# A change to a kernel

A Trainium2 kernel in raw Bass for eight cores. Each change is traced through the code before it is run; then its result is given, and at the end why.

## The inputs

From the reference program:

~~~python
D_MODEL = 1024
BATCH = 8
SEQ = 4096
DEPTH = 1
HEAD_DIM = 64
MIX_WIDTH = D_MODEL
ATTN_WIDTH = MIX_WIDTH // 2
SGU_WIDTH = MIX_WIDTH - ATTN_WIDTH
N_Q_HEADS = ATTN_WIDTH // HEAD_DIM
N_KV_HEADS = 2
Q_PER_KV = N_Q_HEADS // N_KV_HEADS
KV_WIDTH = N_KV_HEADS * HEAD_DIM
N_SGU_HEADS = 8
SGU_HEAD_DIM = SGU_WIDTH // N_SGU_HEADS
WINDOW = 128
BLOCK = 128
CHUNK = 128
NORM_EPS = 1e-5
NEG_INF = -1e30
SPLIT_SIZES = (ATTN_WIDTH, KV_WIDTH, KV_WIDTH, ATTN_WIDTH, SGU_WIDTH, SGU_WIDTH, SGU_WIDTH)
IN_WIDTH = sum(SPLIT_SIZES)
kernel_name = "hybrid_swa_sink_gmlp_parallel_heads"
def setup_inputs(seed: int = 0) -> dict:
    key = jax.random.key(seed)
    ks = jax.random.split(key, 12)
    f32 = jnp.float32
    x = jax.random.normal(ks[0], (BATCH, SEQ, D_MODEL), f32)
    norm_g = 1.0 + 0.02 * jax.random.normal(ks[1], (DEPTH, D_MODEL), f32)
    w_in = jax.random.normal(ks[2], (DEPTH, D_MODEL, IN_WIDTH), f32) * D_MODEL ** -0.5
    b_in = 0.02 * jax.random.normal(ks[3], (DEPTH, IN_WIDTH), f32)
    attn_sinks = 0.5 * jax.random.normal(ks[4], (DEPTH, N_Q_HEADS), f32)
    sgu_ln_g = 1.0 + 0.02 * jax.random.normal(ks[5], (DEPTH, SGU_WIDTH), f32)
    sgu_ln_b = 0.02 * jax.random.normal(ks[6], (DEPTH, SGU_WIDTH), f32)
    sgu_w = jax.random.normal(ks[7], (DEPTH, N_SGU_HEADS, CHUNK, CHUNK), f32) * CHUNK ** -0.5
    sgu_b = 1.0 + 0.02 * jax.random.normal(ks[8], (DEPTH, N_SGU_HEADS, CHUNK), f32)
    w_out = jax.random.normal(ks[9], (DEPTH, MIX_WIDTH, D_MODEL), f32) * MIX_WIDTH ** -0.5
    b_out = 0.02 * jax.random.normal(ks[10], (DEPTH, D_MODEL), f32)
    final_norm_g = 1.0 + 0.02 * jax.random.normal(ks[11], (D_MODEL,), f32)
    return {"x": x, "norm_g": norm_g, "w_in": w_in, "b_in": b_in,
            "attn_sinks": attn_sinks, "sgu_ln_g": sgu_ln_g, "sgu_ln_b": sgu_ln_b,
            "sgu_w": sgu_w, "sgu_b": sgu_b, "w_out": w_out, "b_out": b_out,
            "final_norm_g": final_norm_g}
~~~

## The kernel

This version passes the check below. Parts that the changes do not touch are left out, as marked.

~~~python
from contextlib import ExitStack
import itertools
import numpy as np
import ml_dtypes
import concourse.bass as bass
import concourse.mybir as mybir
from concourse.bass_utils import run_bass_kernel_spmd
F32 = mybir.dt.float32
BF16 = mybir.dt.bfloat16
AF = mybir.ActivationFunctionType
ALU = mybir.AluOpType
D = 1024
T = 4096
NCORES = 8
NT = T // 128
NS = T // 512
EPS = 1e-5
NCB = 22
CB_U, CB_VS, CB_ZS, CB_ZA, CB_Q, CB_K, CB_V = 0, 4, 8, 12, 16, 20, 21
PA_G, PA_BIAS, PA_ID, PA_W = 0, 8, 30, 94
PB_SINK, PB_LNB, PB_LNG, PB_BV, PB_MK, PB_MC, PB_W = 0, 4, 8, 12, 140, 332, 396
BLK_X, BLK_Y, BLK_Z = (0, 3), (1, 4), (2, 5)
S_BANK, V_BANK = 0, 4
POOL_W = ()
X1_BEHIND = (15, 16, 17, 18)
STIR = (24, 4)
LAST_PARTS = (512, 384, 128)
def build_program():
    nc = bass.Bass("TRN2", target_bir_lowering=False)
    def din(name, shape, dt=F32):
        return nc.dram_tensor(name, list(shape), dt, kind="ExternalInput").ap()
# ... lines 32 to 41 left out
    out_d = nc.dram_tensor("out", [T, D], F32, kind="ExternalOutput").ap()
    wout_v = wout_d.rearrange("(k p) c -> k p c", p=128)
    def x_rows(n):
        return x_d[n * 128:(n + 1) * 128, :]
    def out_rows(n):
        return out_d[n * 128:(n + 1) * 128, :]
    with ExitStack() as es:
        def sb(name, shape, dt):
            return es.enter_context(nc.sbuf_tensor(name, list(shape), dt))
        def sem(name):
            return es.enter_context(nc.semaphore(name))
        w_all = sb("w_all", [128, NCB, 8, 128], BF16)
        w_out = sb("w_out_bf", [128, 8, D], BF16)
        xa = sb("xa", [128, 4, D], F32)
        xe = sb("xe", [128, 4, D], F32)
# ... lines 57 to 66 left out
        PT = sb("PT", [128, 2, 1536], BF16)
        ET = sb("ET", [128, 2, 1536], BF16)
        LR = sb("LR", [128, 2, 512], F32)
# ... lines 70 to 75 left out
        WT = sb("WT_bf", [128, 8, 128], BF16)
# ... lines 77 to 80 left out
        gf = sb("gf_sb", [128, D], F32)
        nh = sb("neghalf", [128, 4], F32)
        eps_t = sb("eps_t", [128, 1], F32)
        dmy = sb("dmy", [128, 32], F32)
        st_ss = sb("st_ss", [128, 2, 4], F32)
        st_ms = sb("st_ms", [128, 2, 4], F32)
# ... lines 87 to 91 left out
        st_fs = sb("st_fs", [128, 4], F32)
        st_fm = sb("st_fm", [128, 4], F32)
        st_fr = sb("st_fr", [128, 4], F32)
        pp = es.enter_context(nc.psum_tensor("pp", [128, 8, 512], F32))
        gcol = pa[:, PA_G:PA_G + 8]
        bias_fm = pa[:, PA_BIAS:PA_BIAS + NCB]
        ident = pa[:, PA_ID:PA_W].bitcast(BF16)
        sinks = pb[:, PB_SINK:PB_SINK + 4]
        lnb, lng = pb[:, PB_LNB:PB_LNB + 4], pb[:, PB_LNG:PB_LNG + 4]
        bv_bc = pb[:, PB_BV:PB_BV + 128]
        mask6, mask_c = pb[:, PB_MK:PB_MC].bitcast(BF16), pb[:, PB_MC:PB_W].bitcast(BF16)
        mix32 = mixT[:].bitcast(F32).rearrange("p a b c -> p (a b c)")
        last_x, last_y = sgt[:, 0, :], sgt[:, 1, 0:LAST_PARTS[-1]]
        stage_wT = LR[:].rearrange("p a (h t) -> p (a h) t", t=128)
        full = [sem(f"full{b}") for b in range(8)]
        done = [sem(f"done{b}") for b in range(8)]
        s_sc, s_pv, s_et, s_ln, s_er = sem("s_sc"), sem("s_pv"), sem("s_et"), sem("s_ln"), sem("s_er")
        s_mk, s_fd, s_za, s_ma, s_ms = sem("s_mk"), sem("s_fd"), sem("s_za"), sem("s_ma"), sem("s_ms")
        s_uz, s_gv, s_bn, s_mv, s_ve, s_lr, s_vl = (sem(n) for n in ("s_uz", "s_gv", "s_bn", "s_mv", "s_ve", "s_lr", "s_vl"))
        s_sqx, s_msx, s_rsx, s_xna, s_xnd = (sem(n) for n in ("s_sqx", "s_msx", "s_rsx", "s_xna", "s_xnd"))
        s_bo, s_sqo, s_fm, s_fr, s_y, s_yd, s_yl = (sem(n) for n in ("s_bo", "s_sqo", "s_fm", "s_fr", "s_y", "s_yd", "s_yl"))
        s_wd, s_wp, s_init, s_zero, s_WT, s_es, s_cm = (sem(n) for n in ("s_wd", "s_wp", "s_init", "s_zero", "s_WT", "s_es", "s_cm"))
        s_gfm, s_root, s_end, s_lasty, s_bl = sem("s_gfm"), sem("s_root"), sem("s_end"), sem("s_lasty"), sem("s_bl")
        d_xa = [sem(f"d_xa{i}") for i in range(4)]
        d_xe = [sem(f"d_xe{i}") for i in range(4)]
        d_mx = [sem(f"d_mx{i}") for i in range(4)]
        d_xt = [sem(f"d_xt{i}") for i in range(4)]
        d_wo = [sem(f"d_wo{i}") for i in range(8)]
        d_pa, d_pb, d_bvs, d_wT, d_bsB, d_bout, d_gf = (sem(n) for n in ("d_pa", "d_pb", "d_bvs", "d_wT", "d_bsB", "d_bout", "d_gf"))
        d_o = [sem(f"d_o{i}") for i in range(4)]
        d_end, d_end0 = [sem(f"d_end{i}") for i in range(1, 5)], sem("d_end0")
        at, used = {}, [0] * 8
        def bank(b):
            return pp[:, b, :]
        def stage(cb):
            i = cb % 8
            return xe[:, i, :] if i < 4 else mix32[:, (i - 4) * D:(i - 3) * D]
        def landed(cb):
            i = cb % 8
            return (d_xe[i] if i < 4 else d_mx[i - 4]), 16 * (cb // 8 + 1)
        def converted(cb):
            if cb in POOL_W:
                return s_wp, POOL_W.index(cb) + 1
            return s_wd, cb + 1 - sum(p < cb for p in POOL_W)
        def wide(st, tt):
            return xT[:, st % 2, :, tt * 128:(tt + 1) * 128]
        def kslot(n):
            return (n // 4 % 3) * 4 + n % 4
        def rsx_of(st, tt):
            return 4 * st + tt + 1 if st < 2 else 7 + st
        def blk(i):
            return slice(i * 256, (i + 1) * 256)
        def tensor(e):
            issued = {"scores": 0, "products": 0}
            def banks_free(banks):
                for b in banks:
                    if used[b]:
                        e.wait_ge(done[b], used[b])
            def take(name, b):
                used[b] += 1
                at[name] = (b, used[b])
                if used[b] > 1:
                    e.wait_ge(done[b], used[b] - 1)
                if b < V_BANK and issued["scores"]:
                    e.wait_ge(s_et, issued["scores"])
                if V_BANK <= b < V_BANK + 2 and issued["products"]:
                    e.wait_ge(s_ma, issued["products"])
            def stir(count):
                for _ in range(count):
                    e.matmul(bank(0), lhsT=zsT[:, 0, 0:128], rhs=zsT[:, 0, :], start=True, stop=True)
# ... lines 162 to 172 left out
            def need_w(cb):
                s, v = converted(cb)
                e.wait_ge(s, v)
            def need_xT(st, tt):
                if st < 2:
                    b, k = at["T", st, tt]
                    e.wait_ge(done[b], k)
                else:
                    e.wait_ge(d_xt[tt], 16 * (st - 1))
            def fm(name, st, cb, b):
                take((name, st), b)
                for k in range(8):
                    i = e.matmul(bank(b), lhsT=w_all[:, cb, k, :], rhs=xT[:, st % 2, k, :], start=(k == 0), stop=(k == 7))
                i.then_inc(full[b], 1)
# ... lines 187 to 208 left out
            def vs(st, tt, b):
                take((f"vs{tt}", st), b)
                for k in range(8):
                    i = e.matmul(bank(b), lhsT=wide(st, tt)[:, k, :], rhs=w_all[:, CB_VS:CB_VS + 4, k, :], start=(k == 0), stop=(k == 7))
                i.then_inc(full[b], 1)
            def values(st, b):
                take(("v", st), b)
                for tt in range(4):
                    for k in range(8):
                        i = e.matmul(bank(b)[:, tt * 128:(tt + 1) * 128], lhsT=wide(st, tt)[:, k, :], rhs=w_all[:, CB_V, k, :],
                                     start=(k == 0 and tt == 0), stop=(k == 7), skip_group_check=True)
                i.then_inc(full[b], 1)
            def scores(n):
                st, j = n // 4, n % 4
                if n:
                    e.wait_ge(s_et, n)
                banks_free(range(S_BANK, S_BANK + 4))
                issued["scores"] += 1
                if j == 0:
                    for name in ("q0", "q1", "q2", "q3", "k"):
                        b, k = at[name, st]
                        e.wait_ge(done[b], k)
                cur, prev = kslot(n), kslot(n - 1) if n else kslot(n)
                def quarter(i, g, slot, qh, keys, part):
                    r, q0 = slice(g * 64, (g + 1) * 64), j * 128 + qh * 64
                    return e.matmul(pp[part * 64:(part + 1) * 64, S_BANK + i // 3 * 2 + i % 3 // 2, i % 3 % 2 * 256:(i % 3 % 2 + 1) * 256],
                                    lhsT=kT[r, slot, keys * 64:(keys + 1) * 64], rhs=qT[r, st % 2, :, q0:q0 + 64],
                                    start=True, stop=True, skip_group_check=True)
                def kind_z(g):
                    quarter(BLK_Z[g], g, cur, 0, 0, 0)
                    return quarter(BLK_Z[g], g, prev, 1, 1, 1)
                def kind_x(g):
                    quarter(BLK_X[g], g, cur, 1, 0, 0)
                    return quarter(BLK_X[g], g, cur, 1, 1, 1)
                def kind_y(g):
                    quarter(BLK_Y[g], g, prev, 0, 0, 0)
                    return quarter(BLK_Y[g], g, prev, 0, 1, 1)
                kind_x(0), kind_x(1)
                kind_y(0), kind_y(1)
                kind_z(0)
                kind_z(1).then_inc(s_sc, 1)
            def products(n):
                p2, cur, prev = n % 2, kslot(n), kslot(n - 1)
                banks_free((V_BANK, V_BANK + 1))
                issued["products"] += 1
                if n == 0:
                    e.wait_ge(s_mk, 1)
                else:
                    e.wait_ge(s_fd, 2 * n)
                    e.wait_ge(s_ma, n)
                if n % 4 == 0:
                    b, k = at["v", n // 4]
                    e.wait_ge(done[b], k)
                def half(qh, what, g):
                    return pp[g * 64:(g + 1) * 64, V_BANK + qh, what * 256:(what + 1) * 256]
                def weights(what, slot, r, g):
                    return ones64[r, :] if what else v_r[r, slot, g * 64:(g + 1) * 64]
                for what in range(1 if n else 2):
                    for kh, slot in ((0, cur), (1, prev)) if n else ((0, cur),):
                        r = slice(kh * 64, (kh + 1) * 64)
                        for g in range(2):
                            e.matmul(half(kh, what, g), lhsT=weights(what, slot, r, g), rhs=PT[r, p2, blk(BLK_Z[g])], start=what == 0,
                                     stop=False, skip_group_check=True)
                for what in range(2):
                    for qh, where, slot in ((1, BLK_X, cur), (0, BLK_Y, prev)) if n else ((1, BLK_X, cur),):
                        for g in range(2):
                            i = e.matmul(half(qh, what, g), lhsT=weights(what, slot, slice(0, 128), g),
                                         rhs=(ET if what and n else PT)[:, p2, blk(where[g])],
                                         start=n == 0 and what == 0, stop=True, skip_group_check=True)
                i.then_inc(s_pv, 1)
            def mix(st, jj, b):
                take((f"mix{jj}", st), b)
                if jj == 0:
                    e.wait_ge(s_vl, 4 * st + 4)
                for pc in range(4):
                    for hh in range(2):
                        i = e.matmul(bank(b)[hh * 64:(hh + 1) * 64, pc * 128:(pc + 1) * 128], lhsT=vln[:, pc, (2 * jj + hh) * 64:(2 * jj + hh + 1) * 64],
                                     rhs=WT[:, 2 * jj + hh, :], start=(pc == 0), stop=True, skip_group_check=True)
                i.then_inc(full[b], 1)
# ... lines 288 to 306 left out
            def half_out(n, hf, b):
                out(n, hf, b, 512 * hf, 512)
# ... lines 309 to 443 left out
            half_out(o, 1, 6)
            half_out(o + 1, 0, 0)
            mix(st, 1, 7)
            half_out(o + 1, 1, 6)
            scores(n + 2)
            products(n + 1)
            mix(st, 2, 7)
            half_out(o + 2, 0, 6)
            half_out(o + 2, 1, 0)
            mix(st, 3, 7)
            half_out(o + 3, 0, 6)
            scores(n + 3)
            products(n + 2)
            half_out(o + 3, 1, 7)
            half_out(n, 0, 0)
            half_out(n, 1, 6)
            products(n + 3)
            half_out(n + 1, 0, 7)
            half_out(n + 1, 1, 1)
            half_out(n + 2, 0, 2)
            half_out(n + 2, 1, 3)
            out(n + 3, 0, 0, 0, 512)
            out(n + 3, 1, 7, 512, 384)
            out(n + 3, 2, 6, 896, 128)
        def scalar(e):
            warmed = itertools.count(1)
            def warm(func):
                c = next(warmed)
                e.activation(out=dmy[:, c:c + 1], in_=dmy[:, 0:1], func=func)
            squared = {"x": 0, "o": 0, "last": None}
            def into_junk(which):
                if squared["last"]:
                    e.wait_ge(s_sqx if squared["last"] == "x" else s_sqo, squared[squared["last"]])
                squared[which] += 1
                squared["last"] = which
            def square_x(st, tt):
                e.wait_ge(d_xa[tt], 16 * (st + 1))
                into_junk("x")
                e.activation(out=junk[:], in_=xa[:, tt, :], func=AF.Square, accum_out=st_ss[:, st % 2, tt:tt + 1]).then_inc(s_sqx, 1)
            def scale_x(tt):
                e.wait_ge(s_rsx, rsx_of(0, tt))
                if tt == 3:
                    b, k = at["T", 0, 0]
                    e.wait_ge(full[b], k)
                e.activation(out=xn[:, tt % 3, :], in_=xa[:, tt, :], func=AF.Copy, scale=st_rs[:, 0, tt:tt + 1]).then_inc(s_xna, 1)
            def copy_T(st, tt):
                b, k = at["T", st, tt]
                e.wait_ge(full[b], k)
                e.activation(out=wide(st, tt), in_=bank(b).bitcast(BF16).rearrange("p (c t) -> p c t", c=8), func=AF.Copy).then_inc(done[b], 1)
            def fm(name, st, cb, dst, func):
                b, k = at[name, st]
                e.wait_ge(full[b], k)
                e.activation(out=dst, in_=bank(b), func=func, bias=bias_fm[:, cb:cb + 1]).then_inc(done[b], 1)
            def q(st, c):
                fm(f"q{c}", st, CB_Q + c, qT[:, st % 2, c, :], AF.Identity)
            def k(st):
                ks = (st % 3) * 4
                fm("k", st, CB_K, kT[:, ks:ks + 4, :].rearrange("p a b -> p (a b)"), AF.Identity)
            def gelu_u(st, c):
                if st:
                    e.wait_ge(s_ms, 4 * (st - 1) + c + 1)
                fm(f"u{c}", st, CB_U + c, uT[:, c, :], AF.Gelu)
            def gelu_vs(st, tt):
                b, k = at[f"vs{tt}", st]
                e.wait_ge(done[b], k)
                vb = tt
                e.activation(out=vs_f[:, vb, :], in_=vs_f[:, vb, :], func=AF.Gelu).then_inc(s_gv, 1)
            def silu_zs(st, c):
                if st:
                    e.wait_ge(s_uz, 4 * (st - 1) + c + 1)
                fm(f"zs{c}", st, CB_ZS + c, zsT[:, c, :], AF.Silu)
            def silu_za(st, c):
                if st and c == 0:
                    e.wait_ge(s_za, 4 * st)
                fm(f"za{c}", st, CB_ZA + c, zaT[:, c, :], AF.Silu)
            def exp_s(n):
                e.wait_ge(s_sc, n + 1)
                if n > 1:
                    e.wait_ge(s_pv, n - 1)
                e.activation(out=ET[:, n % 2, :].rearrange("p (g b) -> p g b", g=2),
                             in_=pp[:, S_BANK:S_BANK + 4, :].rearrange("p (g a) b -> p g (a b)", g=2)[:, :, 0:768], func=AF.Exp,
                             scale=0.125).then_inc(s_et, 1)
            def inverse(n):
                lb = n % 2
                e.wait_ge(s_pv, n + 1)
                if n > 1:
                    e.wait_ge(s_ma, n - 1)
                for c in range(4):
                    i = e.activation(out=LR[:, lb, c * 128:(c + 1) * 128].rearrange("p (h q) -> p h q", h=2),
                                     in_=pp[:, V_BANK:V_BANK + 2, 256 + c * 64:256 + (c + 1) * 64], func=AF.Ln, bias=esink[:, c:c + 1])
                i.then_inc(s_ln, 1)
                e.wait_ge(s_ln, n + 1)
                e.activation(out=LR[:, lb, :], in_=LR[:, lb, :], func=AF.Exp, scale=-1.0).then_inc(s_er, 1)
            def square_o(n, buf):
                for hf in range(2):
                    b, k = at[f"o{hf}", n]
                    e.wait_ge(done[b], k)
                into_junk("o")
                e.activation(out=junk[:], in_=buf[:, n % 4, :], func=AF.Square, accum_out=st_fs[:, n % 4:n % 4 + 1]).then_inc(s_sqo, 1)
            e.dma_start(out=pa[:], in_=pa_d).then_inc(d_pa, 16)
            e.wait_ge(s_init, 1)
# ... lines 545 to 575 left out
            e.wait_ge(d_pb, 16)
            e.activation(out=esink[:], in_=sinks, func=AF.Exp).then_inc(s_es, 1)
            q(0, 2)
            q(0, 3)
# ... lines 580 to 620 left out
            for st in range(1, NS - 1):
# ... lines 622 to 650 left out
                exp_s(n + 4)
                inverse(n + 3)
                square_o(o + 2, xe)
                warm(AF.Gelu)
                gelu_u(x1, 0)
                square_o(o + 3, xe)
                gelu_u(x1, 1)
                gelu_vs(x1, 0)
                gelu_u(x1, 2)
                gelu_vs(x1, 1)
                gelu_u(x1, 3)
                gelu_vs(x1, 2)
                gelu_vs(x1, 3)
                warm(AF.Silu)
                silu_zs(x1, 0)
                silu_zs(x1, 1)
                if more:
                    square_x(st + 3, 0)
                silu_zs(x1, 2)
                if more:
                    square_x(st + 3, 1)
                silu_zs(x1, 3)
                if more:
                    square_x(st + 3, 2)
                silu_za(x1, 0)
                silu_za(x1, 1)
                if more:
                    square_x(st + 3, 3)
                silu_za(x1, 2)
                silu_za(x1, 3)
            st, o = NS - 1, 4 * (NS - 2)
            n = 4 * st
            warm(AF.Exp)
            exp_s(n + 1)
            inverse(n)
            square_o(o, xe)
            exp_s(n + 2)
            inverse(n + 1)
            square_o(o + 1, xe)
            exp_s(n + 3)
            inverse(n + 2)
            square_o(o + 2, xe)
            square_o(o + 3, xe)
            inverse(n + 3)
            square_o(n, xa)
            tail_scalar(e, square_o)
        def root(e, s, sq, bias):
            e.activation(out=st_fr[:, s:s + 1], in_=sq, func=AF.Ln, scale=1.0 / D, bias=bias).then_inc(s_root, 1)
            e.wait_ge(s_root, 1)
            e.activation(out=st_fr[:, s:s + 1], in_=st_fr[:, s:s + 1], func=AF.Exp, scale=-0.5).then_inc(s_root, 1)
        LAST = NT - 1
        def tail_scalar(e, square_o):
            square_o(NT - 3, xa)
            square_o(NT - 2, xa)
            par = LAST % 2
            e.wait_ge(s_sqo, NT - 1)
            for i, (c0, width) in enumerate(((0, 512), (512, 384))):
                b, k = at[f"o{i}", LAST]
                e.wait_ge(done[b], k)
                e.activation(out=junk[:, c0:c0 + width], in_=xa[:, 3, c0:c0 + width], func=AF.Square,
                             accum_out=st_ms[:, par, i:i + 1]).then_inc(s_sqo, 1)
            e.wait_ge(s_gfm, 1)
            e.wait_ge(s_fr, NT - 2)
            e.activation(out=xa[:, 1, :], in_=xa[:, 1, :], func=AF.Copy, scale=st_fr[:, 1:2]).then_inc(s_yl, 1)
            e.wait_ge(s_sqo, NT + 1)
            e.wait_ge(s_end, 2)
            root(e, 3, st_ms[:, par, 1:2], st_fm[:, 3:4])
            e.wait_ge(s_gfm, 2)
            e.wait_ge(s_root, 2)
            e.activation(out=last_x, in_=last_x, func=AF.Copy, scale=st_fr[:, 3:4]).then_inc(s_yl, 1)
            e.wait_ge(s_yl, 2)
            e.dma_start(out=out_rows(LAST)[:, 0:512], in_=last_x).then_inc(d_end0, 16)
        def vector(e):
            def convert(cb):
                s, v = landed(cb)
                e.wait_ge(s, v)
                e.tensor_tensor(out=w_all[:, cb, :, :], in0=stage(cb).rearrange("p (k c) -> p k c", k=8),
                                in1=gcol.unsqueeze(2).to_broadcast([128, 8, 128]), op=ALU.mult).then_inc(s_wd, 1)
            def scale_x(st, tt):
                e.wait_ge(s_rsx, rsx_of(st, tt))
                if st:
                    ot, ow = (st, 0) if tt == 3 else (st - 1, tt or 3)
                    if ot > 1:
                        e.wait_ge(d_xt[ow], 16 * (ot - 1))
                    else:
                        b, k = at["T", ot, ow]
                        e.wait_ge(full[b], k)
                e.tensor_scalar(out=xn[:, tt % 3, :], in0=xa[:, tt, :], scalar1=st_rs[:, st % 2, tt:tt + 1], scalar2=None,
                                op0=ALU.mult).then_inc(s_xnd, 1)
            def copy_T(st, tt):
                b, k = at["T", st, tt]
                e.wait_ge(full[b], k)
                e.tensor_copy(out=wide(st, tt), in_=bank(b).bitcast(BF16).rearrange("p (c t) -> p c t", c=8)).then_inc(done[b], 1)
            def q(st, c):
                b, k = at[f"q{c}", st]
                e.wait_ge(full[b], k)
                e.tensor_scalar(out=qT[:, st % 2, c, :], in0=bank(b), scalar1=bias_fm[:, CB_Q + c:CB_Q + c + 1], scalar2=None,
                                op0=ALU.add).then_inc(done[b], 1)
            def v(st):
                b, k = at["v", st]
                ks = (st % 3) * 4
                e.wait_ge(full[b], k)
                e.tensor_tensor(out=v_r[:, ks:ks + 4, :], in0=bank(b).rearrange("p (a c) -> p a c", a=4),
                                in1=bv_bc.unsqueeze(1).to_broadcast([128, 4, 128]), op=ALU.add).then_inc(done[b], 1)
            def vs_bias(st, tt):
                b, k = at[f"vs{tt}", st]
                e.wait_ge(full[b], k)
                if st:
                    e.wait_ge(s_vl, 4 * st + tt - 3)
                e.tensor_tensor(out=vs_f[:, tt, :], in0=bank(b), in1=bvs[:], op=ALU.add).then_inc(done[b], 1)
            def vs_stats(st, tt):
                t = 4 * st + tt
                e.wait_ge(s_gv, t + 1)
                e.bn_stats(out=st_bn[:, t % 4, :], in_=vs_f[:, t % 4, :]).then_inc(s_bn, 1)
            def vs_aggr(st, tt):
                t = 4 * st + tt
                e.wait_ge(s_bn, t + 1)
                e.bn_aggr(out=st_mv[:, t % 4, :], in_=st_bn[:, t % 4, :]).then_inc(s_mv, 1)
            def vs_norm(st, tt):
                t = 4 * st + tt
                if st and tt == 0:
                    b, k = at["mix3", st - 1]
                    e.wait_ge(full[b], k)
                e.wait_ge(s_lr, t + 1)
                e.tensor_scalar(out=vln[:, tt, :], in0=vs_f[:, t % 4, :], scalar1=st_mv[:, t % 4, 0:1], scalar2=st_lr[:, t % 4:t % 4 + 1],
                                op0=ALU.subtract, op1=ALU.mult).then_inc(s_vl, 1)
            def gate(st, c):
                b, k = at[f"u{c}", st]
                e.wait_ge(done[b], k)
                b, k = at[f"zs{c}", st]
                e.wait_ge(done[b], k)
                e.tensor_tensor(out=uT[:, c, :], in0=uT[:, c, :], in1=zsT[:, c, :], op=ALU.mult).then_inc(s_uz, 1)
            def mixed(st, jj):
                b, k = at[f"mix{jj}", st]
                t = 4 * st + jj
                e.wait_ge(full[b], k)
                if t > 1:
                    e.wait_ge(s_ms, t - 1)
                e.scalar_tensor_tensor(out=sgt[:, jj % 2, :].rearrange("p (c t) -> p c t", c=4), in0=bank(b).rearrange("p (c t) -> p c t", c=4),
                                       scalar=lng[:, jj:jj + 1], in1=Cmat[:, jj, :].unsqueeze(1).to_broadcast([128, 4, 128]),
                                       op0=ALU.mult, op1=ALU.add).then_inc(done[b], 1)
            def mask(n):
                e.wait_ge(s_et, n + 1)
                if n > 1:
                    e.wait_ge(s_pv, n - 1)
                to, of = (t[:, n % 2, :].rearrange("p (i c q) -> p i c q", i=6, c=4) for t in (PT, ET))
                m = mask6.rearrange("p (i q) -> p i q", i=6).unsqueeze(2).to_broadcast([128, 6, 4, 64])
                e.tensor_tensor(out=to, in0=of, in1=m, op=ALU.mult).then_inc(s_mk, 1)
            def fold(n):
                e.wait_ge(s_mk, n + 1)
                for rows, where in ((slice(64, 128), BLK_X), (slice(0, 64), BLK_Y)):
                    to, z = (t[rows, n % 2, :].rearrange("p (i q) -> p i q", i=6) for t in (ET, PT))
                    pick, rest = (slice(w[0], w[1] + 1, w[1] - w[0]) for w in (where, BLK_Z))
                    e.tensor_tensor(out=to[:, pick], in0=z[:, pick], in1=z[:, rest], op=ALU.add).then_inc(s_fd, 1)
            def gated(n):
                st, j, lb = n // 4, n % 4, n % 2
                e.wait_ge(s_za, n + 1)
                if st > 1 and j == 0:
                    b, k = at["o1", 4 * (st - 2) + 3]
                    e.wait_ge(full[b], k)
                e.tensor_tensor(out=mixT[:, st % 2, 0:4, j * 128:(j + 1) * 128].rearrange("p c (h q) -> p h c q", h=2),
                                in0=pp[:, V_BANK:V_BANK + 2, 0:256].rearrange("p h (c q) -> p h c q", c=4),
                                in1=LR[:, lb, :].rearrange("p (c h q) -> p h c q", c=4, h=2), op=ALU.mult).then_inc(s_ma, 1)
            def residual(n, hf, buf, c0, width):
                b, k = at[f"o{hf}", n]
                if hf == 0 and n < NT - 4:
                    e.wait_ge(s_bo, n + 1)
                elif hf == 0:
                    e.wait_ge(s_bl, n - NT + 5)
                e.wait_ge(full[b], k)
                e.tensor_tensor(out=buf[:, n % 4, c0:c0 + width], in0=bank(b)[:, 0:width], in1=buf[:, n % 4, c0:c0 + width],
                                op=ALU.add).then_inc(done[b], 1)
            def halves(n, hf):
                residual(n, hf, xe if n < NT - 4 else xa, 512 * hf, 512)
            def with_bias(n):
                if n < NT - 4:
                    e.wait_ge(d_xe[n % 4], 48 + 16 * (n // 4 + 1))
                    if n == 0:
                        e.wait_ge(d_bout, 16)
                    e.tensor_tensor(out=xe[:, n % 4, :], in0=xe[:, n % 4, :], in1=bout[:], op=ALU.add).then_inc(s_bo, 1)
                else:
                    e.wait_ge(s_xnd, 3 + n - 4)
                    e.tensor_tensor(out=xa[:, n % 4, :], in0=xa[:, n % 4, :], in1=bout[:], op=ALU.add).then_inc(s_bl, 1)
            def normed(n):
                if n == 0:
                    e.wait_ge(d_gf, 16)
                e.wait_ge(s_fr, n + 1)
                e.scalar_tensor_tensor(out=xe[:, n % 4, :], in0=xe[:, n % 4, :], scalar=st_fr[:, n % 4:n % 4 + 1], in1=gf[:],
                                       op0=ALU.mult, op1=ALU.mult).then_inc(s_y, 1)
            def normed_last(n):
                e.wait_ge(s_fr, n + 1)
                e.scalar_tensor_tensor(out=xa[:, n % 4, :], in0=xa[:, n % 4, :], scalar=st_fr[:, n % 4:n % 4 + 1], in1=gf[:],
                                       op0=ALU.mult, op1=ALU.mult).then_inc(s_yd, 1)
            def gates(n):
                if n == 0:
                    for c in range(4):
                        b, k = at[f"za{c}", 0]
                        e.wait_ge(done[b], k)
                e.wait_ge(s_er, n + 1)
                e.tensor_tensor(out=LR[:, n % 2, :].rearrange("p (c q) -> p c q", c=4), in0=LR[:, n % 2, :].rearrange("p (c q) -> p c q", c=4),
                                in1=zaT[:, :, n * 128:(n + 1) * 128], op=ALU.mult).then_inc(s_za, 1)
            def WT_bf():
                e.wait_ge(d_wT, 16)
                e.wait_ge(d_pb, 16)
                e.tensor_tensor(out=WT[:], in0=stage_wT, in1=mask_c.unsqueeze(1).to_broadcast([128, 8, 128]), op=ALU.mult).then_inc(s_WT, 1)
            def Cmat_of():
                b, k = at["cmat"]
                e.wait_ge(d_bsB, 16)
                e.wait_ge(full[b], k)
                for jj in range(4):
                    i = e.scalar_tensor_tensor(out=Cmat[:, jj, :], in0=bank(b)[:, jj * 128:(jj + 1) * 128], scalar=lnb[:, jj:jj + 1],
                                               in1=Cmat[:, jj, :], op0=ALU.mult, op1=ALU.add)
                i.then_inc(done[b], 1)
            e.memset(zsT[:, 0, :], 0.0).then_inc(s_zero, 1)
            e.wait_ge(d_pa, 16)
# ... lines 866 to 955 left out
            gate(1, 3)
            with_bias(2)
            for st in range(1, NS - 1):
                n, o, x1 = 4 * st, 4 * (st - 1), st + 1
                def early(tt):
                    if st + 2 < NS:
                        scale_x(st + 2, tt)
                    else:
                        with_bias(n + 4 + tt)
                q(x1, 0)
                if st == 1:
                    mask(n)
                    fold(n)
                mask(n + 1)
                fold(n + 1)
                mixed(st, 0)
                if st > 1:
                    early(0)
                gated(n)
                halves(o, 0)
                if st > 1:
# ... lines 977 to 1032 left out
                vs_aggr(x1, 3)
                with_bias(n)
                vs_norm(x1, 3)
                gate(x1, 0)
                gate(x1, 1)
                with_bias(n + 1)
                gate(x1, 2)
                with_bias(n + 2)
                gate(x1, 3)
                with_bias(n + 3)
            st, o = NS - 1, 4 * (NS - 2)
            n = 4 * st
            halves(o, 0)
            mask(n + 1)
            fold(n + 1)
            mixed(st, 0)
            halves(o, 1)
            gated(n)
            halves(o + 1, 0)
            mixed(st, 1)
            halves(o + 1, 1)
            mask(n + 2)
            fold(n + 2)
            gated(n + 1)
            mixed(st, 2)
            halves(o + 2, 0)
            normed(o)
            halves(o + 2, 1)
            mixed(st, 3)
            halves(o + 3, 0)
            mask(n + 3)
            fold(n + 3)
            normed(o + 1)
            gated(n + 2)
            halves(o + 3, 1)
            halves(n, 0)
            normed(o + 2)
            halves(n, 1)
            halves(n + 1, 0)
            normed(o + 3)
            halves(n + 1, 1)
            gated(n + 3)
            halves(n + 2, 0)
            normed_last(n)
            halves(n + 2, 1)
            residual(n + 3, 0, xa, 0, 512)
            residual(n + 3, 1, xa, 512, 384)
            par = LAST % 2
            b, k = at["o2", LAST]
            width = LAST_PARTS[2]
            e.wait_ge(full[b], k)
            e.wait_ge(s_ms, NT)
            e.tensor_tensor(out=last_y, in0=bank(b)[:, 0:width], in1=xa[:, 3, D - width:], op=ALU.add).then_inc(s_lasty, 1)
            e.tensor_tensor(out=bank(b)[:, 0:width], in0=bank(b)[:, 0:width], in1=xa[:, 3, D - width:], op=ALU.add).then_inc(s_lasty, 1)
            e.wait_ge(s_lasty, 2)
            e.scalar_tensor_tensor(out=bank(b)[:, width:2 * width], in0=bank(b)[:, 0:width], scalar=1.0 / D, in1=last_y, op0=ALU.mult,
                                   op1=ALU.mult, accum_out=st_ms[:, par, 2:3]).then_inc(s_lasty, 1)
            e.wait_ge(s_sqo, NT + 1)
            e.tensor_scalar(out=st_fm[:, 3:4], in0=st_ms[:, par, 0:1], scalar1=1.0 / D, scalar2=EPS, op0=ALU.mult, op1=ALU.add).then_inc(s_end, 1)
            e.wait_ge(s_end, 1)
            e.wait_ge(s_lasty, 3)
            e.tensor_tensor(out=st_fm[:, 3:4], in0=st_fm[:, 3:4], in1=st_ms[:, par, 2:3], op=ALU.add).then_inc(s_end, 1)
            normed_last(n + 2)
            e.wait_ge(s_root, 2)
            e.scalar_tensor_tensor(out=xa[:, 3, 512:D - width], in0=xa[:, 3, 512:D - width], scalar=st_fr[:, 3:4], in1=gf[:, 512:D - width],
                                   op0=ALU.mult, op1=ALU.mult).then_inc(s_yd, 1)
            e.scalar_tensor_tensor(out=xa[:, 3, D - width:], in0=bank(b)[:, 0:width], scalar=st_fr[:, 3:4], in1=gf[:, D - width:],
                                   op0=ALU.mult, op1=ALU.mult).then_inc(s_yd, 1)
        def gpsimd(e):
            def rstd_x(st, a, b):
                e.wait_ge(s_sqx, 4 * st + b)
                par, k = st % 2, rsx_of(st, a)
                e.tensor_scalar(out=st_ms[:, par, a:b], in0=st_ss[:, par, a:b], scalar1=1.0 / D, scalar2=EPS, op0=ALU.mult,
                                op1=ALU.add).then_inc(s_msx, 1)
                e.wait_ge(s_msx, k)
                e.tensor_tensor(out=st_rs[:, par, a:b], in0=st_ms[:, par, a:b], in1=nh[:, 0:b - a], op=ALU.pow).then_inc(s_rsx, 1)
            def rstd_vs(st, tt):
                t = 4 * st + tt
# ... lines 1111 to 1115 left out
                e.tensor_tensor(out=st_lr[:, v:v + 1], in0=st_ve[:, v:v + 1], in1=nh[:, 0:1], op=ALU.pow).then_inc(s_lr, 1)
            def rstd_o(n):
                s = n % 4
                e.wait_ge(s_sqo, n + 1)
                e.tensor_scalar(out=st_fm[:, s:s + 1], in0=st_fs[:, s:s + 1], scalar1=1.0 / D, scalar2=EPS, op0=ALU.mult,
                                op1=ALU.add).then_inc(s_fm, 1)
                e.wait_ge(s_fm, n + 1)
                e.tensor_tensor(out=st_fr[:, s:s + 1], in0=st_fm[:, s:s + 1], in1=nh[:, 0:1], op=ALU.pow).then_inc(s_fr, 1)
            def sgu(st, jj):
                b, k = at[f"mix{jj}", st]
                if st > 1 and jj == 0:
                    ob, ok = at["o1", 4 * (st - 2) + 3]
                    e.wait_ge(full[ob], ok)
                e.wait_ge(s_uz, 4 * st + jj + 1)
                e.wait_ge(done[b], k)
                e.tensor_tensor(out=mixT[:, st % 2, 4 + jj, :], in0=sgt[:, jj % 2, :], in1=uT[:, jj, :], op=ALU.mult).then_inc(s_ms, 1)
            def gates(n):
                st, j, lb = n // 4, n % 4, n % 2
                if j == 0:
                    for c in range(4):
                        b, k = at[f"za{c}", st]
                        e.wait_ge(done[b], k)
                e.wait_ge(s_er, n + 1)
                e.tensor_tensor(out=LR[:, lb, :].rearrange("p (c q) -> p c q", c=4), in0=LR[:, lb, :].rearrange("p (c q) -> p c q", c=4),
                                in1=zaT[:, :, j * 128:(j + 1) * 128], op=ALU.mult).then_inc(s_za, 1)
            def load_w_out(k):
                e.dma_start(out=w_out[:, k, :], in_=wout_v[k]).then_inc(d_wo[k], 16)
# ... lines 1143 to 1190 left out
                rstd_vs(x1, 0)
                rstd_vs(x1, 1)
                rstd_vs(x1, 2)
                rstd_vs(x1, 3)
            st, o = NS - 1, 4 * (NS - 2)
            n = 4 * st
            gates(n)
            sgu(st, 0)
            sgu(st, 1)
            gates(n + 1)
            rstd_o(o)
            sgu(st, 2)
            sgu(st, 3)
            rstd_o(o + 1)
            gates(n + 2)
            rstd_o(o + 2)
            rstd_o(o + 3)
            gates(n + 3)
            rstd_o(n)
            rstd_o(n + 1)
            e.tensor_tensor(out=xa[:, 1, :], in0=xa[:, 1, :], in1=gf[:], op=ALU.mult).then_inc(s_gfm, 1)
            b, k = at["o0", LAST]
            e.wait_ge(done[b], k)
            e.wait_ge(s_ms, NT)
            e.tensor_tensor(out=last_x, in0=xa[:, 3, 0:512], in1=gf[:, 0:512], op=ALU.mult).then_inc(s_gfm, 1)
            rstd_o(n + 2)
        def sync(e):
            def load_x(st, tt):
                if st:
                    s, v = (s_xnd, tt + 1) if st == 1 and tt < 2 else (s_xna, tt - 1) if st == 1 else (s_xnd, 3 + 4 * (st - 2) + tt)
                    e.wait_ge(s, v)
                e.dma_start(out=xa[:, tt, :], in_=x_rows(4 * st + tt)).then_inc(d_xa[tt], 16)
            def load_w(cb):
                if cb >= 8:
                    s, v = converted(cb - 8)
                    e.wait_ge(s, v)
                e.dma_start(out=stage(cb), in_=win_d[cb]).then_inc(landed(cb)[0], 16)
            def load_xe(n):
                s = n % 4
                if n < 4:
                    c, v = converted(16 + s)
                    e.wait_ge(c, v)
                else:
                    e.wait_ge(d_o[s], 16 * (n // 4))
                e.dma_start(out=xe[:, s, :], in_=x_rows(n)).then_inc(d_xe[s], 16)
            def turn(st, tt):
                if tt == 0:
                    b, k = at["v" if st == 2 else "za3", st - 2]
                    e.wait_ge(full[b], k)
                e.wait_ge(s_xnd, 3 + 4 * (st - 1) + tt)
                e.dma_start_transpose(out=wide(st, tt), in_=xn[:, tt % 3, :]).then_inc(d_xt[tt], 16)
            def store(n):
                e.wait_ge(s_y, n + 1)
                e.dma_start(out=out_rows(n), in_=xe[:, n % 4, :]).then_inc(d_o[n % 4], 16)
            for tt in range(4):
                load_x(0, tt)
# ... lines 1247 to 1263 left out
            load_xe(3)
            e.dma_start(out=gf[:], in_=gf_d).then_inc(d_gf, 16)
            for tt in range(4):
                turn(2, tt)
                load_x(3, tt)
            for st in range(1, NS - 1):
                n, o = 4 * st, 4 * (st - 1)
                if st + 2 < NS:
                    for tt in range(4):
                        turn(st + 2, tt)
                        if st + 3 < NS:
                            load_x(st + 3, tt)
                store(o)
                store(o + 1)
                load_xe(n)
                store(o + 2)
                load_xe(n + 1)
                store(o + 3)
                load_xe(n + 2)
                load_xe(n + 3)
            o, n = 4 * (NS - 2), 4 * (NS - 1)
            store(o)
            store(o + 1)
            store(o + 2)
            store(o + 3)
            e.wait_ge(s_yd, 1)
            e.dma_start(out=out_rows(n), in_=xa[:, 0, :]).then_inc(d_end[0], 16)
            e.wait_ge(s_yl, 1)
            e.dma_start(out=out_rows(n + 1), in_=xa[:, 1, :]).then_inc(d_end[1], 16)
            e.wait_ge(s_yd, 2)
            e.dma_start(out=out_rows(n + 2), in_=xa[:, 2, :]).then_inc(d_end[2], 16)
            e.wait_ge(s_yd, 4)
            e.dma_start(out=out_rows(LAST)[:, 512:], in_=xa[:, 3, 512:]).then_inc(d_end[3], 16)
            for s in range(4):
                e.wait_ge(d_o[s], 16 * (NS - 1))
                e.wait_ge(d_end[s], 16)
            e.wait_ge(d_end0, 16)
        with nc.Block() as block:
            block.tensor(tensor)
            block.scalar(scalar)
            block.vector(vector)
            block.gpsimd(gpsimd)
            block.sync(sync)
    return nc
def _host_layout(inp):
    w_in = np.asarray(inp["w_in"])[0]
    b_in = np.asarray(inp["b_in"])[0]
# ... lines 1311 to 1326 left out
    def words(m):
        return np.ascontiguousarray(m.astype(ml_dtypes.bfloat16)).view(f32)
# ... lines 1329 to 1337 left out
_NC_CACHE = {}
# ... lines 1339 to 1353 left out
~~~

## The check

Each version is built for the chip and then run in the instruction-level simulator with its race detector on. The run must end, and the outputs must be finite and agree with the reference within bounds. A version can fail by a data race, a semaphore race, a deadlock, NaN or inf, wrong values, a read of memory that it has not written, or a refusal by the build. The simulator fills memory that was never written with NaN and refuses most reads of bytes that still belong to an earlier tile. The race detector takes semaphore waits and drains, with what follows from them, as order. Queue order serves between TensorE's matmuls and transposes, except in the row-tile case below; on another engine it does not order a compute instruction's write after an earlier compute instruction's read, whatever the distance. It also counts as data races, when nothing orders them, two engines on one PSUM bank and 32-partition quadrant, reads included; two matmuls from different row tiles of one tiling mode into one bank and quadrant; and two Pool instructions in which different Q7 cores both read or both write the same 16 partitions, the cores being counted from each operand's start partition. A wait on an engine's compute instruction covers its earlier compute instructions. Most reads of SBUF or PSUM bytes last written under another tensor's name are refused, padding included.

## Change 1, to the kernel above

~~~diff
--- before.py
+++ after.py
@@ -101,6 +101,7 @@
         bv_bc = pb[:, PB_BV:PB_BV + 128]
         mask6, mask_c = pb[:, PB_MK:PB_MC].bitcast(BF16), pb[:, PB_MC:PB_W].bitcast(BF16)
         mix32 = mixT[:].bitcast(F32).rearrange("p a b c -> p (a b c)")
+        late_y = xe[:, 0, 512:]
         last_x, last_y = sgt[:, 0, :], sgt[:, 1, 0:LAST_PARTS[-1]]
         stage_wT = LR[:].rearrange("p a (h t) -> p (a h) t", t=128)
         full = [sem(f"full{b}") for b in range(8)]
@@ -119,7 +120,7 @@
         d_wo = [sem(f"d_wo{i}") for i in range(8)]
         d_pa, d_pb, d_bvs, d_wT, d_bsB, d_bout, d_gf = (sem(n) for n in ("d_pa", "d_pb", "d_bvs", "d_wT", "d_bsB", "d_bout", "d_gf"))
         d_o = [sem(f"d_o{i}") for i in range(4)]
-        d_end, d_end0 = [sem(f"d_end{i}") for i in range(1, 5)], sem("d_end0")
+        d_end, d_end0, d_end1 = [sem(f"d_end{i}") for i in range(2, 6)], sem("d_end0"), sem("d_end1")
         at, used = {}, [0] * 8
         def bank(b):
             return pp[:, b, :]
@@ -450,15 +451,15 @@
             mix(st, 2, 7)
             half_out(o + 2, 0, 6)
             half_out(o + 2, 1, 0)
+            half_out(o + 3, 0, 6)
             mix(st, 3, 7)
-            half_out(o + 3, 0, 6)
             scores(n + 3)
             products(n + 2)
             half_out(o + 3, 1, 7)
             half_out(n, 0, 0)
             half_out(n, 1, 6)
+            half_out(n + 1, 0, 7)
             products(n + 3)
-            half_out(n + 1, 0, 7)
             half_out(n + 1, 1, 1)
             half_out(n + 2, 0, 2)
             half_out(n + 2, 1, 3)
@@ -657,24 +658,32 @@
                 gelu_u(x1, 1)
                 gelu_vs(x1, 0)
                 gelu_u(x1, 2)
+                if st == 1:
+                    square_x(st + 3, 0)
                 gelu_vs(x1, 1)
                 gelu_u(x1, 3)
+                if st == 1:
+                    square_x(st + 3, 1)
                 gelu_vs(x1, 2)
+                if st == 1:
+                    square_x(st + 3, 2)
                 gelu_vs(x1, 3)
                 warm(AF.Silu)
                 silu_zs(x1, 0)
                 silu_zs(x1, 1)
-                if more:
+                if st == 1:
+                    square_x(st + 3, 3)
+                elif more:
                     square_x(st + 3, 0)
                 silu_zs(x1, 2)
-                if more:
+                if more and st > 1:
                     square_x(st + 3, 1)
                 silu_zs(x1, 3)
-                if more:
+                if more and st > 1:
                     square_x(st + 3, 2)
                 silu_za(x1, 0)
                 silu_za(x1, 1)
-                if more:
+                if more and st > 1:
                     square_x(st + 3, 3)
                 silu_za(x1, 2)
                 silu_za(x1, 3)
@@ -687,36 +696,43 @@
             exp_s(n + 2)
             inverse(n + 1)
             square_o(o + 1, xe)
+            square_o(o + 2, xe)
             exp_s(n + 3)
             inverse(n + 2)
-            square_o(o + 2, xe)
             square_o(o + 3, xe)
             inverse(n + 3)
             square_o(n, xa)
             tail_scalar(e, square_o)
-        def root(e, s, sq, bias):
-            e.activation(out=st_fr[:, s:s + 1], in_=sq, func=AF.Ln, scale=1.0 / D, bias=bias).then_inc(s_root, 1)
-            e.wait_ge(s_root, 1)
-            e.activation(out=st_fr[:, s:s + 1], in_=st_fr[:, s:s + 1], func=AF.Exp, scale=-0.5).then_inc(s_root, 1)
         LAST = NT - 1
         def tail_scalar(e, square_o):
-            square_o(NT - 3, xa)
-            square_o(NT - 2, xa)
+            def root(s, sq, bias, count):
+                e.wait_ge(s_y, NT - 8 + s + 1)
+                e.activation(out=st_fr[:, s:s + 1], in_=sq, func=AF.Ln, scale=1.0 / D, bias=bias).then_inc(s_root, 1)
+                e.wait_ge(s_root, 2 * count - 1)
+                e.activation(out=st_fr[:, s:s + 1], in_=st_fr[:, s:s + 1], func=AF.Exp, scale=-0.5).then_inc(s_root, 1)
             par = LAST % 2
-            e.wait_ge(s_sqo, NT - 1)
-            for i, (c0, width) in enumerate(((0, 512), (512, 384))):
+            def square_last(i, c0, width):
                 b, k = at[f"o{i}", LAST]
                 e.wait_ge(done[b], k)
+                if i == 0:
+                    e.wait_ge(s_sqo, NT - 1)
                 e.activation(out=junk[:, c0:c0 + width], in_=xa[:, 3, c0:c0 + width], func=AF.Square,
                              accum_out=st_ms[:, par, i:i + 1]).then_inc(s_sqo, 1)
+            for s in range(3):
+                if s:
+                    square_o(NT - 4 + s, xa)
+                e.wait_ge(s_sqo, NT - 3 + s)
+                root(s, st_fs[:, s:s + 1], eps_t[:, 0:1], s + 1)
+            square_last(0, 0, 512)
             e.wait_ge(s_gfm, 1)
-            e.wait_ge(s_fr, NT - 2)
-            e.activation(out=xa[:, 1, :], in_=xa[:, 1, :], func=AF.Copy, scale=st_fr[:, 1:2]).then_inc(s_yl, 1)
+            e.wait_ge(s_root, 6)
+            e.activation(out=late_y, in_=late_y, func=AF.Copy, scale=st_fr[:, 2:3]).then_inc(s_yl, 1)
+            square_last(1, 512, 384)
             e.wait_ge(s_sqo, NT + 1)
             e.wait_ge(s_end, 2)
-            root(e, 3, st_ms[:, par, 1:2], st_fm[:, 3:4])
+            root(3, st_ms[:, par, 1:2], st_fm[:, 3:4], 4)
             e.wait_ge(s_gfm, 2)
-            e.wait_ge(s_root, 2)
+            e.wait_ge(s_root, 8)
             e.activation(out=last_x, in_=last_x, func=AF.Copy, scale=st_fr[:, 3:4]).then_inc(s_yl, 1)
             e.wait_ge(s_yl, 2)
             e.dma_start(out=out_rows(LAST)[:, 0:512], in_=last_x).then_inc(d_end0, 16)
@@ -837,9 +853,10 @@
                 e.wait_ge(s_fr, n + 1)
                 e.scalar_tensor_tensor(out=xe[:, n % 4, :], in0=xe[:, n % 4, :], scalar=st_fr[:, n % 4:n % 4 + 1], in1=gf[:],
                                        op0=ALU.mult, op1=ALU.mult).then_inc(s_y, 1)
-            def normed_last(n):
-                e.wait_ge(s_fr, n + 1)
-                e.scalar_tensor_tensor(out=xa[:, n % 4, :], in0=xa[:, n % 4, :], scalar=st_fr[:, n % 4:n % 4 + 1], in1=gf[:],
+            def normed_last(n, width):
+                s = n % 4
+                e.wait_ge(s_root, 2 * s + 2)
+                e.scalar_tensor_tensor(out=xa[:, s, 0:width], in0=xa[:, s, 0:width], scalar=st_fr[:, s:s + 1], in1=gf[:, 0:width],
                                        op0=ALU.mult, op1=ALU.mult).then_inc(s_yd, 1)
             def gates(n):
                 if n == 0:
@@ -962,8 +979,8 @@
                         scale_x(st + 2, tt)
                     else:
                         with_bias(n + 4 + tt)
-                q(x1, 0)
-                if st == 1:
+                if st == 1:
+                    q(x1, 0)
                     mask(n)
                     fold(n)
                 mask(n + 1)
@@ -1039,6 +1056,8 @@
                 gate(x1, 2)
                 with_bias(n + 2)
                 gate(x1, 3)
+                if st + 2 < NS:
+                    q(st + 2, 0)
                 with_bias(n + 3)
             st, o = NS - 1, 4 * (NS - 2)
             n = 4 * st
@@ -1053,29 +1072,31 @@
             halves(o + 1, 1)
             mask(n + 2)
             fold(n + 2)
+            halves(o + 2, 0)
+            mixed(st, 2)
             gated(n + 1)
-            mixed(st, 2)
-            halves(o + 2, 0)
+            halves(o + 2, 1)
             normed(o)
-            halves(o + 2, 1)
+            halves(o + 3, 0)
             mixed(st, 3)
-            halves(o + 3, 0)
             mask(n + 3)
             fold(n + 3)
+            halves(o + 3, 1)
+            gated(n + 2)
             normed(o + 1)
-            gated(n + 2)
-            halves(o + 3, 1)
             halves(n, 0)
+            halves(n, 1)
             normed(o + 2)
-            halves(n, 1)
             halves(n + 1, 0)
             normed(o + 3)
             halves(n + 1, 1)
             gated(n + 3)
+            normed_last(n, D)
             halves(n + 2, 0)
-            normed_last(n)
+            normed_last(n + 1, D)
             halves(n + 2, 1)
             residual(n + 3, 0, xa, 0, 512)
+            normed_last(n + 2, 512)
             residual(n + 3, 1, xa, 512, 384)
             par = LAST % 2
             b, k = at["o2", LAST]
@@ -1092,8 +1113,7 @@
             e.wait_ge(s_end, 1)
             e.wait_ge(s_lasty, 3)
             e.tensor_tensor(out=st_fm[:, 3:4], in0=st_fm[:, 3:4], in1=st_ms[:, par, 2:3], op=ALU.add).then_inc(s_end, 1)
-            normed_last(n + 2)
-            e.wait_ge(s_root, 2)
+            e.wait_ge(s_root, 8)
             e.scalar_tensor_tensor(out=xa[:, 3, 512:D - width], in0=xa[:, 3, 512:D - width], scalar=st_fr[:, 3:4], in1=gf[:, 512:D - width],
                                    op0=ALU.mult, op1=ALU.mult).then_inc(s_yd, 1)
             e.scalar_tensor_tensor(out=xa[:, 3, D - width:], in0=bank(b)[:, 0:width], scalar=st_fr[:, 3:4], in1=gf[:, D - width:],
@@ -1197,23 +1217,23 @@
             gates(n)
             sgu(st, 0)
             sgu(st, 1)
+            rstd_o(o)
             gates(n + 1)
-            rstd_o(o)
             sgu(st, 2)
+            rstd_o(o + 1)
+            rstd_o(o + 2)
             sgu(st, 3)
-            rstd_o(o + 1)
             gates(n + 2)
-            rstd_o(o + 2)
             rstd_o(o + 3)
             gates(n + 3)
-            rstd_o(n)
-            rstd_o(n + 1)
-            e.tensor_tensor(out=xa[:, 1, :], in0=xa[:, 1, :], in1=gf[:], op=ALU.mult).then_inc(s_gfm, 1)
+            b, k = at["o1", NT - 2]
+            e.wait_ge(done[b], k)
+            e.wait_ge(d_o[0], 16 * (NS - 1))
+            e.tensor_tensor(out=late_y, in0=xa[:, 2, 512:], in1=gf[:, 512:], op=ALU.mult).then_inc(s_gfm, 1)
             b, k = at["o0", LAST]
             e.wait_ge(done[b], k)
             e.wait_ge(s_ms, NT)
             e.tensor_tensor(out=last_x, in0=xa[:, 3, 0:512], in1=gf[:, 0:512], op=ALU.mult).then_inc(s_gfm, 1)
-            rstd_o(n + 2)
         def sync(e):
             def load_x(st, tt):
                 if st:
@@ -1273,8 +1293,11 @@
                         turn(st + 2, tt)
                         if st + 3 < NS:
                             load_x(st + 3, tt)
-                store(o)
-                store(o + 1)
+                        if st == 1 and tt in (0, 2):
+                            store(o + tt // 2)
+                if st > 1:
+                    store(o)
+                    store(o + 1)
                 load_xe(n)
                 store(o + 2)
                 load_xe(n + 1)
@@ -1288,16 +1311,19 @@
             store(o + 3)
             e.wait_ge(s_yd, 1)
             e.dma_start(out=out_rows(n), in_=xa[:, 0, :]).then_inc(d_end[0], 16)
+            e.wait_ge(s_yd, 2)
+            e.dma_start(out=out_rows(n + 1), in_=xa[:, 1, :]).then_inc(d_end[1], 16)
+            e.wait_ge(s_yd, 3)
+            e.dma_start(out=out_rows(n + 2)[:, 0:512], in_=xa[:, 2, 0:512]).then_inc(d_end[2], 16)
             e.wait_ge(s_yl, 1)
-            e.dma_start(out=out_rows(n + 1), in_=xa[:, 1, :]).then_inc(d_end[1], 16)
-            e.wait_ge(s_yd, 2)
-            e.dma_start(out=out_rows(n + 2), in_=xa[:, 2, :]).then_inc(d_end[2], 16)
-            e.wait_ge(s_yd, 4)
+            e.dma_start(out=out_rows(n + 2)[:, 512:], in_=late_y).then_inc(d_end1, 16)
+            e.wait_ge(s_yd, 5)
             e.dma_start(out=out_rows(LAST)[:, 512:], in_=xa[:, 3, 512:]).then_inc(d_end[3], 16)
             for s in range(4):
                 e.wait_ge(d_o[s], 16 * (NS - 1))
                 e.wait_ge(d_end[s], 16)
             e.wait_ge(d_end0, 16)
+            e.wait_ge(d_end1, 16)
         with nc.Block() as block:
             block.tensor(tensor)
             block.scalar(scalar)
~~~

### Trace

1. Hunks in order.
- `late_y = xe[:, 0, 512:]`: a new view of xe slot 0.
- `d_end` is renumbered to names d_end2..d_end5, and `d_end1` is new.
- tensor tail: `half_out(o + 3, 0, 6)` moves ahead of `mix(st, 3, 7)`, and `half_out(n + 1, 0, 7)` ahead of `products(n + 3)`.
- scalar loop: at st == 1 the four `square_x(4, tt)` come earlier.
- scalar tail: `square_o(o + 2)` is earlier; `root` now serves tiles 28 to 30 as well; `late_y` is scaled.
- vector: `normed_last` waits s_root and takes a width; q(·,0) moves to the previous iteration's end; tail order changes.
- gpsimd tail: rstd_o(28..30) are removed, a `late_y` product is added, and the order changes.
- sync: at st == 1 store(0) and store(1) sit inside the turn loop; the end stores use s_yd 1, 2, 3, 5 and s_yl 1.

2. Semaphore names: d_end2..5, d_end0 and d_end1 are distinct. `d_end[0..3]` still has four entries, each waited at 16.

3. Square counts. square_o(0..28) gives s_sqo = 29. In the `for s in range(3)` loop, s=0 waits NT-3 = 29, s=1 waits 30 after square_o(29), and s=2 waits 31 after square_o(30). `square_last(0)` waits 31, then gives 32; `square_last(1)` gives 33 = NT+1, which scalar and vector await. junk: the wait at 31 covers all earlier squares, and the two last squares write disjoint columns.

4. Root counts. count=1: Ln makes 1, wait 1, Exp makes 2. count=2: Ln 3, wait 3, Exp 4. count=3: 5, 6. count=4: 7, wait 7, Exp 8. Vector waits 2, 4, 6 (`2 * s + 2`) and 8, scalar waits 6 and 8. Only scalar increments, so the counts agree.

5. Does `root` overwrite st_fr[:, s] while normed(24+s) reads it? `e.wait_ge(s_y, NT - 8 + s + 1)` asks for 25+s, the count after normed(24+s). normed itself waited s_fr, so Pool's older pow write is ordered too. s=3 asks for 28, the final total.

6. Does square_o(28+s) overwrite st_fs[s] before Pool rstd_o(24+s) read it? square_o(28) waits done of o0 and o1 of tile 28. On vector normed(24) comes before `halves(n, 0)`, normed(25) before halves(28,0), normed(26) before `halves(n + 1, 0)`. normed waits s_fr, which follows Pool's read. Ordered for all three.

7. st_fm[:, 3:4] is written by vector at the end. The last Pool reader is rstd_o(27), and normed(27) waited s_fr 28 on vector. The removed rstd_o calls leave s_fr at 28, and no printed wait asks for more.

8. eps_t[:, 0:1] is now the Ln bias. Its printed definition is only the sb line; its writer would be among the left-out initial lines (gpsimd is partly left out, and scalar starts with `e.wait_ge(s_init, 1)`). No printed line writes it, so this cannot be decided here. The name and the s_init pattern point to an initial fill with EPS. Operand form is legal: the Trainium skill's ScalarE page allows a [128,1] per-partition bias pointer.

9. late_y. Previous users of xe slot 0: normed(24) write, square_o(24) read, store(24) read. Pool waits `d_o[0]` at 16*7 = 112; slot 0 stores are tiles 0, 4, ..., 24, seven in all, so 112 is the last store. Pool's rstd_o(24) waited s_sqo 25, ordering the square's read. Its source xa[:, 2, 512:] is complete through done of ("o1", 30). Scalar scales after s_gfm 1 and s_root 6; sync stores after s_yl 1. `normed_last(n + 2, 512)` touches only columns 0:512, disjoint from Pool's read, and follows square_o(30) through s_root 6. gf is already covered through normed(0)'s d_gf wait.

10. End stores: s_yd 1, 2, 3 are tiles 28, 29 and the half of 30, and 4, 5 the two pieces of tile 31. sync waits 5 for the last. s_yl 2 is last_x, stored by scalar.

11. Does the tail deadlock (n=28, o=24)? Follow the bank waits.
- mix2 into bank 7 needs mixed(1). half_out(26,0,6) needs halves(25,1). half_out(26,1,0) needs s_et 31 from exp_s(30). half_out(27,0,6) needs halves(26,0), which vector now runs before mixed(2) and which needs only the earlier matmul. mix3 needs mixed(2), needing s_ms 29 from sgu 0.
- scores(31) frees banks 0..3, so it needs halves(26,1), behind gated(29) on vector. gated(29) needs gates(29), inverse(29), products(29): all before scores(31) on tensor, and before the moved square_o(26) on scalar.
- Pool's rstd_o(24) ahead of gates(29) needs square_o(24), before exp_s(30) on scalar. Closed.
- square_o(26) before exp_s(31) needs halves(26,0) and halves(26,1); neither needs exp_s(31).

12. Continue. normed(24) has s_fr 25. halves(27,0), mixed(3) (s_ms 30, sgu 1), mask(31) after exp_s(31). halves(27,1) needs half_out(27,1,7), after products(30), which needs gated(29) and fold(30): earlier. gated(30) needs gates(30): Pool before it runs sgu 2, rstd_o(25), rstd_o(26), sgu 3; mixed(3) is earlier on vector. half_out(29,0,7) before products(31) needs halves(27,1) and mix tile 29, gated earlier; its own lines in `out` are left out. halves(29,0) follows halves(28,*). products(31) needs gated(30), earlier. gated(31) needs inverse(31), after square_o(27). normed_last(28) needs root(0), after square_o(28) and s_y 25. All move forward.

13. The last pieces: root(2) precedes `square_last(0)` on scalar, so normed_last(30) does not wait on residual(31,1). Scalar's s_gfm 1 wait needs halves(30,1) and store(24), both independent of it. square_last(1) then meets residual(31,1). s_end 2 needs s_sqo 33, already given. Closed.

14. q hoist: st=1 calls q(2,0) at the start; ends of st=1..5 call q(3..7,0); st=6 stops on `st + 2 < NS`. Each stage once. It passes only `with_bias(n + 3)`, whose s_bo is awaited by vector's residual alone, so tensor cannot be waiting on it. The full wait still orders the qT write after the older scores.

15. Early square_x(4,tt) at st=1. Data: load_x(4,tt) waits s_xnd 11+tt; vector makes 2 + 4 + 4 by stage 2, so scale_x(3,tt) is count 11+tt. d_xa value 80 for stage 4. st_ss parity 0 was read by rstd_x(2), long before through scale_x(2) and the loads.

16. Can it hang? square_x(4,2) sits before gelu_vs(2,3), so it needs scale_x(3,2) before vector's vs_stats(2,3); load_x(4,1) needs store(0), hence normed(0), and load_x(4,3) needs store(1), hence normed(1). normed(0) and normed(1) need square_o(0) and (1), earlier on scalar. scale_x(3,3) needs turn(3,0), placed before store(0). The vector positions of scale_x(3,·) and normed(0..1) at st=1 are left out; no printed line puts them behind these gelus.

17. Weighing: every printed count, wait and overlap agrees. The riskiest new access is Pool's write of late_y over xe slot 0, closed by `e.wait_ge(d_o[0], 16 * (NS - 1))`. Remaining doubts are the unseen fill of eps_t and the unseen vector order at st=1, where a fault would be a bad read or a hang. The forecast is a pass.

Verdict before the run: it passes the check (chance of passing: 82 in 100).

### Result

The version passed the check.

## Why change 1 passed

A near version failed with a data race:

~~~text
RaceCondition: Single-core race (core 0)
READ(xa) without proper synchronization with prior op WRITE(xa) which is Pool instruction #225, but this READ is only synchronized with Pool instructions through #224.
Prior Instruction I-7105 :  PL TensorTensor out=[dt.float32@xa_set+2560:[[4096, 128], [1, 512]]] in=[dt.float32@xa_set+2560:[[4096, 128], [1, 512]], dt.float32@gf_sb_set+512:[[1024, 128], [1, 512]]] op=AluOpType.mult  update:S[s_gfm]++1
[cut]
~~~

From that version to this one:

~~~diff
--- before.py
+++ after.py
@@ -102,4 +102,5 @@
         mask6, mask_c = pb[:, PB_MK:PB_MC].bitcast(BF16), pb[:, PB_MC:PB_W].bitcast(BF16)
         mix32 = mixT[:].bitcast(F32).rearrange("p a b c -> p (a b c)")
+        late_y = xe[:, 0, 512:]
         last_x, last_y = sgt[:, 0, :], sgt[:, 1, 0:LAST_PARTS[-1]]
         stage_wT = LR[:].rearrange("p a (h t) -> p (a h) t", t=128)
@@ -120,5 +121,5 @@
         d_pa, d_pb, d_bvs, d_wT, d_bsB, d_bout, d_gf = (sem(n) for n in ("d_pa", "d_pb", "d_bvs", "d_wT", "d_bsB", "d_bout", "d_gf"))
         d_o = [sem(f"d_o{i}") for i in range(4)]
-        d_end, d_end0 = [sem(f"d_end{i}") for i in range(1, 5)], sem("d_end0")
+        d_end, d_end0, d_end1 = [sem(f"d_end{i}") for i in range(2, 6)], sem("d_end0"), sem("d_end1")
         at, used = {}, [0] * 8
         def bank(b):
@@ -726,5 +727,5 @@
             e.wait_ge(s_gfm, 1)
             e.wait_ge(s_root, 6)
-            e.activation(out=xa[:, 2, 512:], in_=xa[:, 2, 512:], func=AF.Copy, scale=st_fr[:, 2:3]).then_inc(s_yl, 1)
+            e.activation(out=late_y, in_=late_y, func=AF.Copy, scale=st_fr[:, 2:3]).then_inc(s_yl, 1)
             square_last(1, 512, 384)
             e.wait_ge(s_sqo, NT + 1)
@@ -1228,5 +1229,6 @@
             b, k = at["o1", NT - 2]
             e.wait_ge(done[b], k)
-            e.tensor_tensor(out=xa[:, 2, 512:], in0=xa[:, 2, 512:], in1=gf[:, 512:], op=ALU.mult).then_inc(s_gfm, 1)
+            e.wait_ge(d_o[0], 16 * (NS - 1))
+            e.tensor_tensor(out=late_y, in0=xa[:, 2, 512:], in1=gf[:, 512:], op=ALU.mult).then_inc(s_gfm, 1)
             b, k = at["o0", LAST]
             e.wait_ge(done[b], k)
@@ -1313,6 +1315,7 @@
             e.dma_start(out=out_rows(n + 1), in_=xa[:, 1, :]).then_inc(d_end[1], 16)
             e.wait_ge(s_yd, 3)
+            e.dma_start(out=out_rows(n + 2)[:, 0:512], in_=xa[:, 2, 0:512]).then_inc(d_end[2], 16)
             e.wait_ge(s_yl, 1)
-            e.dma_start(out=out_rows(n + 2), in_=xa[:, 2, :]).then_inc(d_end[2], 16)
+            e.dma_start(out=out_rows(n + 2)[:, 512:], in_=late_y).then_inc(d_end1, 16)
             e.wait_ge(s_yd, 5)
             e.dma_start(out=out_rows(LAST)[:, 512:], in_=xa[:, 3, 512:]).then_inc(d_end[3], 16)
@@ -1321,4 +1324,5 @@
                 e.wait_ge(d_end[s], 16)
             e.wait_ge(d_end0, 16)
+            e.wait_ge(d_end1, 16)
         with nc.Block() as block:
             block.tensor(tensor)
~~~

The delicate place is Pool's gf product for tile 30's right half. Pool starts it after `b, k = at["o1", NT - 2]` and `e.wait_ge(done[b], k)`. ScalarE's `square_o(NT - 4 + s, xa)` at s = 2 reads the whole row xa[:, 2, :] on the same done counts, and nothing orders the two. With `out=late_y, in0=xa[:, 2, 512:]` both only read xa, so no order is needed. The target xe[:, 0, 512:] is free after `e.wait_ge(d_o[0], 16 * (NS - 1))`: 112, seven stores, tiles 0 to 24.

The near version wrote xa[:, 2, 512:] in place. Its message names that write: offset 2560 = 2*1024 + 512. The reader is cut, but the later Copy and store of those bytes wait for s_gfm 1 and s_yl 1, which leaves square_o(30). That read is ordered after gates(31) through s_za, gated(31) and tile 30's done, so gates(31) is likely #224 and the product #225. Unordered, the square could also have summed gf-scaled values (not run).

The rule is the checker's: between two engines such as these, order comes from semaphore waits and drains, with what follows from them. In the earlier passing kernel the in-place product on xa[:, 1, :] followed `rstd_o(n + 1)`, whose `e.wait_ge(s_sqo, n + 1)` waited for square_o(29). This change removes that call.

On a chip. No chip run of this version is shown, and a pass in the simulator leaves that open.

The trace in hindsight. The forecast was right. Step 9 decided it: 112 is indeed seven stores, and the source is complete at done of ("o1", 30). It did not set Pool's product against square_o(30), which runs unordered beside it and is safe only because both read xa. Step 17 likewise credits only the `d_o[0]` wait; the separate target matters as much. The recounts hold: s_sqo 29, 30, 31, 33; s_root 2 to 8; s_y 25 + s; s_xnd 11 + tt. Steps 8, 12 and 16 rested partly on left-out lines (the eps_t fill, `out`, the vector order at st == 1); the pass closes these doubts for the simulator only.

To carry over. When a change drops a statistics step before a product on another engine, check whether that step's wait was what held an in-place write behind the squaring read of the same row; a separate target removes that need but must itself be ordered after its last reader.
